# A change to a kernel

A Trainium2 kernel in raw Bass. Each change is traced through the code before it is run; then its result is given, and at the end why.

## The inputs

From the reference program:

~~~python
D_MODEL = 1024
BATCH = 1
SEQ = 512
DEPTH = 2
GRID_W = 64
CTX_LEN = 256
HEAD_DIM = 64
GQA_Q_HEADS = 8
GQA_KV_HEADS = 2
GQA_GROUP = GQA_Q_HEADS // GQA_KV_HEADS
DIFF_HEADS = 4
DIFF_V_DIM = 2 * HEAD_DIM
CONV_CH = 512
CONV_WIDTH = 31
D_FF = -(-8 * D_MODEL // (3 * 256)) * 256
Q_BLOCK = 128
ROPE_THETA = 10000.0
EPS = 1e-6
ATTN_SCALE = HEAD_DIM ** -0.5
GQA_Q_W = GQA_Q_HEADS * HEAD_DIM
GQA_KV_W = GQA_KV_HEADS * HEAD_DIM
DIFF_QK_W = DIFF_HEADS * 2 * HEAD_DIM
DIFF_V_W = DIFF_HEADS * DIFF_V_DIM
CONV_IN_W = 2 * CONV_CH
IN_WIDTHS = (GQA_Q_W, GQA_KV_W, GQA_KV_W, DIFF_QK_W, DIFF_QK_W, DIFF_V_W, CONV_IN_W)
D_IN = sum(IN_WIDTHS)
IN_OFFSETS = tuple(int(v) for v in np.cumsum(IN_WIDTHS)[:-1])
N_BRANCH = 3
kernel_name = "hybrid_gqa_diffattn_conformer_prefix_dit"
~~~

The reference program's inputs, by name, type and shape:

~~~text
x: float32 [1, 512, 1024]
c: float32 [1, 1024]
ctx: float32 [1, 256, 1024]
c_ctx: float32 [1024]
w_mod: float32 [2, 1024, 6144]
b_mod: float32 [2, 6144]
g_norm1: float32 [2, 1024]
w_in: float32 [2, 1024, 3328]
w_gate: float32 [2, 1024, 3072]
b_gate: float32 [2, 3072]
g_q_gqa: float32 [2, 64]
g_k_gqa: float32 [2, 64]
g_q_diff: float32 [2, 64]
g_k_diff: float32 [2, 64]
lambda_q1: float32 [2, 64]
lambda_k1: float32 [2, 64]
lambda_q2: float32 [2, 64]
lambda_k2: float32 [2, 64]
g_subln: float32 [2, 128]
w_dw: float32 [2, 31, 512]
b_dw: float32 [2, 512]
g_conv_ln: float32 [2, 512]
b_conv_ln: float32 [2, 512]
w_a: float32 [2, 512, 1024]
w_b: float32 [2, 512, 1024]
w_c: float32 [2, 512, 1024]
w_out: float32 [2, 1024, 1024]
g_norm2: float32 [2, 1024]
w_ffn_in: float32 [2, 1024, 5632]
w_ffn_out: float32 [2, 2816, 1024]
~~~

## The kernel

This version passes the check below. Parts that the changes do not touch are left out, as marked.

~~~python
from contextlib import ExitStack, contextmanager
import math
import numpy as np
import concourse.bass as bass
from concourse import mybir
F32 = mybir.dt.float32
F32R = mybir.dt.float32r
ALU = mybir.AluOpType
ACT = mybir.ActivationFunctionType
AX_X = mybir.AxisListType.X
P = 128
D = 1024
KC = D // P
DEPTH = 2
LAT, CTX = 512, 256
TOK = LAT + CTX
# ... lines 17 to 20 left out
CONV_CH, TAPS = 512, 31
CC = CONV_CH // P
# ... lines 23 to 27 left out
HEADS = 8
# ... lines 29 to 36 left out
OPENING = [6, 4]
# ... lines 38 to 40 left out
SLOTS, STAGES = 3, 2
EARLY = 4
# ... lines 43 to 47 left out
MOD_GROUP = 256
# ... lines 49 to 52 left out
STREAMS = [2, 2, 2, 1, 1, 1, 1]
# ... lines 54 to 58 left out
TURNED = [0, 1, 2, 6, 3, 4, 5]
RAW_SLOTS = 4
SOON = [SH2, SC2]
# ... lines 62 to 64 left out
V_BMOD = V_C + KC * 2
# ... lines 66 to 69 left out
V_BDW = V_GSUB + DEPTH
# ... lines 71 to 74 left out
K_COS, K_SIN, K_ONES, K_BLOCK, K_ID = 0, LAT, 2 * LAT, 2 * LAT + P, 2 * LAT + 2 * P
# ... lines 76 to 79 left out
    def at(self, name, off=0):
        v = self.n.get(name, 0) + off
        for i, per in self.loops:
            if per.get(name):
                v = i * per[name] + v
        return v
    def pair(self, name, off=0):
        return self.banks[name][self.n.get(name, 0) + off]
    def step(self, name, k=1):
        self.n[name] = self.n.get(name, 0) + k
# ... lines 90 to 97 left out
def merge_order(l):
    half = lambda q, here=True: [("mod", q, None)] if l == 0 and here else []
    order = [("gate", 0, j) for j in range(EARLY)]
    for b in range(2):
        for j in range(KC):
            here = b == 0 and j >= EARLY
            order += half(0, here) + ([("gate", b, j)] if b or j >= EARLY else [])
            order += half(1, here) + [("branch", b, j)]
    order += [("gate", 2, j) for j in AHEAD[l]] + [("gate", 2, 0)]
    for j in range(KC):
        order += ([("gate", 2, j)] if j and j not in AHEAD[l] else []) + [("branch", 2, j)]
    return order
def weight_tiles(upto=None):
    w = []
    for l in range(DEPTH):
        w += [KC * P] * 26
        if l == upto:
            return w
        w += [CC * P if kind == "branch" else KC * P for kind, _, _ in merge_order(l)]
        w += [KC * P] * KC
        for g, (_, n) in enumerate(GROUPS):
            w += [KC * P] * (2 * n) + [n * P] * KC
    return w
# ... lines 121 to 132 left out
def build(nc, xT, vecs, consts, wdw, w_mod, w_in, w_gate, w_br, w_out, w_fi, w_fo, out):
    x_next = nc.dram_tensor("x_next", (P, KC, LAT), F32).ap()
    with ExitStack() as ctx:
# ... lines 136 to 138 left out
        def S(name):
            if name not in sems:
                sems[name] = ctx.enter_context(nc.semaphore("s_" + name))
            return sems[name]
# ... lines 143 to 148 left out
        WHI = sb("WHI", [P, SLOTS, KC * P], F32R)
        WLO = sb("WLO", [P, SLOTS, KC * P], F32R)
        STG = sb("STG", [P, STAGES, KC * P], F32)
        with nc.sbuf_tensor("UNDERX", [P, 4 * TOK], F32), nc.sbuf_tensor("XP", [P, 2 * 6 * 256], F32R) as XP:
            pass
        X = sb("X", [P, KC, TOK], F32)
        M = sb("M", [P, KC * TOK], F32)
        U = sb("U", [P, CC * UW], F32)
        G = sb("G", [P, TOK], F32)
        T = sb("T", [P, TOK], F32)
        R = sb("R", [P, TOK], F32)
        V = sb("V", [P, V_LAM], F32)
        K = sb("K", [P, CONSTS], F32)
        WDW = sb("WDW", [P, DEPTH, CC, 4 * TAPS4], F32)
        MOD = sb("MOD", [P, DEPTH, 6, KC, 2], F32)
        A = sb("A", [P, DEPTH, 2, KC, 2], F32)
        SCX = sb("SCX", [P, 4 * KC + P - 4], F32R)
        NEGLAM = sb("NEGLAM", [P, DEPTH], F32)
        GS = sb("GS", [P, DEPTH], F32)
        EC = sb("EC", [P, 4], F32)
        SC = sb("SC", [P, KC, 2], F32)
        NM = sb("NM", [P, 4], F32)
        L = sb("L", [P, 4], F32)
        RL = sb("RL", [P, 4], F32)
        RLN = sb("RLN", [P, 2], F32)
        v4 = lambda t, o, a, b: t[:, o:o + a * b].rearrange("p (a b) -> p a b", b=b)
        cat = lambda t, k, n=TOK: v4(t, k * n, 1, n)[:, 0, :]
        QB = RB[:, 0:4 * TOK].rearrange("p (b s t) -> p b s t", b=2, s=2)
        KB = RB[:, 4 * TOK:8 * TOK].rearrange("p (b s t) -> p b s t", b=2, s=2)
        VB = RB[:, 8 * TOK:12 * TOK].rearrange("p (b s k d) -> p b s k d", b=2, s=2, k=6)
        PT = RB[:, 12 * TOK:16 * TOK].rearrange("p (s k q) -> p s k q", s=2, k=6)
        PTS = [[PT[:, s] for s in range(2)],
# ... lines 181 to 183 left out
        VGM = RB[:, 8 * TOK:10 * TOK].rearrange("p (k m c) -> p k m c", k=6, m=2)
        pairs = lambda t: t[:, 0:3 * P].rearrange("p (k m d) -> p k m d", k=3, m=2)
        BR = RB[:, :].rearrange("p (s k t) -> p s k t", s=2, k=KC)
# ... lines 187 to 190 left out
        PR = M[:, 0:4 * TOK].rearrange("p (n t) -> p n t", n=4)
# ... lines 192 to 202 left out
        SOON_SUM = [[soon(6), soon(12)], [soon(15), soon(18)]]
        GV = [[t[:, o + D * i:o + D * (i + 1)] for i in range(n)]
# ... lines 205 to 207 left out
        ONES, BLOCK, IDENT = (K[:, o:o + P] for o in (K_ONES, K_BLOCK, K_ID))
        ps = lambda n, w: ctx.enter_context(nc.psum_tensor(n, [P, w], F32))
        acc = [ps("acc0", 512), ps("acc1", 512)]
        aux = [ps("aux0", 512), ps("aux1", 512)]
        sco = [ps("sco0", 1024), ps("sco1", 1024)]
        def n_tok(l):
            return TOK if l == 0 else LAT
        def ranges(l, wide):
            if l == 0:
                return [(0, 384), (384, 384)]
            return [(0, LAT), (LAT, CTX)] if wide else [(0, LAT)]
        def blocks(l):
            return [(0, 0), (256, 0)] + ([(LAT, 4)] if l == 0 else [])
        def qtiles(l):
# ... lines 222 to 227 stand in the diff
        nb = lambda l: len(blocks(l))
        kind_of = lambda j: "gqa" if j < 4 else "diff" if j < HEADS else "gate"
        kv_buffer = lambda j: 0 if j < 4 else (j - 3) % 2
        grouped_pair = lambda item: item[0] < 4 and item[1] % 2
        def attention_items(l):
            return [(j, i, q, k0) for j in range(HEADS) for i, (q, k0, _) in enumerate(qtiles(l))]
        def next_tiles(l, j):
            wide, slim = ranges(l, True), ranges(l, False)
            if j == HEADS:
                return [(f"m{i}", slim) for i in range(EARLY)]
# ... lines 238 to 241 left out
        def slot_ends(l, j):
            fill, done, out, total = slot_steps(l, j), 0, [], OPENING[l] if j == 1 else 0
            ends = [(name, r, r == len(rngs) - 1) for name, rngs in next_tiles(l, j) for r in range(len(rngs))]
            for n in fill:
                total += n
                out.append(ends[done:total // KC])
# ... lines 248 to 253 stand in the diff
            pieces = [len(stream_pieces(0, n_tok(k))) for k in range(DEPTH)]
            return 4 * sum(pieces[:l]) + max(0, j - 4) * pieces[l]
        def qk_count(l, j):
            return 13 * l + (2 + j if j < 4 else 5 + 2 * (j - 3))
        def raws(l, counts, g, i):
            order = [(a, b) for a in range(len(GROUPS)) for b in [("up", f) for f in range(GROUPS[a][1])] + [("down", j) for j in range(KC)]]
            table = {"up": RAW_UP, "down": RAW_DOWN}
            done = sum(table[kind][a][b] for a, (kind, b) in order[:order.index((g, (counts, i)))])
            return range(done, done + table[counts][g][i]) if l == 0 else range(0)
        def raws_upto(tiles):
            ends, done = [], 0
            for a, (_, n) in enumerate(GROUPS):
                for kind, b, w in [("up", f, 2) for f in range(n)] + [("down", j, 1) for j in range(KC)]:
# ... lines 267 to 274 stand in the diff
            return sco[i % 2][:, o:o + 2 * KC].rearrange("p (k s) -> p k s", s=2)
        def paired(l, j):
# ... lines 277 to 279 left out
        def madds(l, b, j):
            return 1 + sum(2 * KC * nr(k) for k in range(l)) + ((b - 1) * KC + j + 1) * nr(l)
        def ahead_store(l, j, a, w):
            if l:
                return X[:, AHEAD[l].index(j), a:a + w]
# ... lines 285 to 290 left out
        def wait_read(eng, c, kind, *backs):
            for back in backs:
                b, n = c.pair(kind, -back)
                eng.wait_ge(S(f"{kind}_free{b}"), n + 2)
# ... lines 295 to 317 left out
        at = {}
        tile_end = []
        tile_width = weight_tiles()
        block = ctx.enter_context(nc.Block())
        @block.sync
        def _(sp):
# ... lines 324 to 423 left out
        def _(pool):
            c = Counts(banks)
            def split(n):
                t = c.at("tile")
                s, g = t % SLOTS, t % STAGES
                for h, (a, w) in enumerate(halves(n)):
                    pool.wait_ge(S("w_hi"), 2 * t + h + 1)
# ... lines 431 to 436 stand in the diff
            nc.gpsimd.memset(WDW[:, :, :, TAPS:4 * TAPS4], 0.0).then_inc(S("wdw_zero"), 1)
            nc.gpsimd.memset(SCX[:, :].bitcast(F32), 0.0).then_inc(S("scx_zero"), 1)
            nc.gpsimd.memset(MOD[:, 1, :, :, :], 0.0).then_inc(S("mod_zero"), 1)
            nc.gpsimd.memset(T[:, :], 0.0).then_inc(S("t_zero"), 1)
# ... lines 441 to 453 stand in the diff
                    if c.at("tile") == hi:
                        pool.wait_ge(S("w_split"), 2 * hi)
                    split(CC * P if kind == "branch" else KC * P)
                for _ in c.repeat(pool, 4, per_out(l)):
                    for s in range(2):
                        split(KC * P)
                for g, (k0, n) in enumerate(GROUPS):
                    for f in range(n):
                        for s in range(2):
                            split(KC * P)
# ... lines 464 to 466 left out
        def _(pe):
# ... lines 468 to 478 left out
            def close_acc(mm, b):
                mm.then_inc(S("acc_full"), 1)
# ... lines 481 to 504 left out
            def tile(kn, moving, rngs, ready=None, between=None, name=None, where=None, gate=False):
                s = c.at("tile") % SLOTS
                where = where or (len(rngs) - 1, kn // 2)
                for n, (a, w) in enumerate(rngs):
                    dst = open_aux() if gate else open_acc()
                    for k in range(kn):
# ... lines 511 to 516 left out
                        mm = product(dst[:, 0:w], WHI[:, s, k * P:(k + 1) * P], WLO[:, s, k * P:(k + 1) * P],
# ... lines 518 to 525 left out
            def tile_pair(rngs, others, ready, name, other, sem="h_ready", lag=0):
# ... lines 527 to 529 left out
                for step in range(KC + lag):
                    for n, k in enumerate((step, step - lag)):
# ... lines 532 to 538 left out
                        for i, (dst, (a, w)) in enumerate(zip(odsts, others) if n else zip(dsts, rngs)):
                            mm = product(dst[:, 0:w], WHI[:, s, k * P:(k + 1) * P], WLO[:, s, k * P:(k + 1) * P],
# ... lines 541 to 556 left out
            def branch_tile(l, b, j, between=None):
                tile(CC, lambda s, k: PAIR[:, HOME[4 * (b % 2) + k], s, :], ranges(l, False), name=(l, b, j, "br"),
                     ready=("bsplit", 8 * l + 4 * b) if b < 2 else ("c_split", CC * l), between=between)
# ... lines 560 to 569 left out
            def tile_chunks(name, rngs):
                s = c.at("tile") % SLOTS
                for n, (a, w) in enumerate(rngs):
                    dst = open_acc()
                    for k in range(KC):
                        if n == 0 and k in (0, KC // 2):
                            wait_half(k // (KC // 2))
                        mm = product(dst[:, 0:w], WHI[:, s, k * P:(k + 1) * P], WLO[:, s, k * P:(k + 1) * P],
# ... lines 578 to 585 left out
            def mod_half(q):
# ... lines 587 to 591 left out
                for k in range(4):
                    if k % 2 == 0:
                        wait_half(k // 2)
                    for w in (WHI, WLO):
                        mm = nc.tensor.matmul(sco[0][:, row:row + MOD_GROUP], SCX[:, 4 * (4 * q + k):4 * (4 * q + k) + P],
                                              w[:, s, k * MOD_GROUP:(k + 1) * MOD_GROUP],
                                              start=(q == k == 0 and w is WHI), stop=(q == 1 and k == 3 and w is WLO))
                mm.then_inc(S("mod_full"), 1)
# ... lines 600 to 603 left out
            def turn_mod():
# ... lines 605 to 609 left out
                for k in range(2):
                    t = nc.tensor.transpose(sco[1][:, 4 * k:4 * k + 4], MROW[g % 2][:, k * P:(k + 1) * P], IDENT[0:4, 0:4])
                t.then_inc(S("mod_turned"), 1)
            def turn_soon(n):
# ... lines 614 to 628 stand in the diff
                                              start=True, stop=True)
# ... lines 630 to 636 stand in the diff
                wait_free("acc", *uses)
                for i in range(2):
                    dst = open_aux()
                    for k in range(3):
                        t = nc.tensor.transpose(dst[:, k * P:(k + 1) * P], XS[:, 1, (3 * i + k) * P:(3 * i + k + 1) * P], IDENT)
                    at[name, i] = c.at("aux")
                    close_aux(t)
            def scores(l, g, j, q, k0):
# ... lines 645 to 648 left out
                for a, w, o in ([(0, LAT, 0), (LAT, CTX, LAT)] if k0 == 0 else [(LAT, CTX, 0)]):
                    for n, (x, y) in enumerate(((0, 0), (0, 1), (1, 0))):
                        for m in range(2):
                            h = slice(m * HEAD, m * HEAD + HEAD)
                            mm = nc.tensor.matmul(sco[m][:, o:o + w], QB[h, j % 2, x, q:q + P], KB[h, kv, y, a:a + w],
                                                  start=n == 0, stop=n == 2)
# ... lines 655 to 663 stand in the diff
                    for n, k in enumerate(part):
                        t = nc.tensor.transpose(dst[:, n * P:(n + 1) * P], PR[:, slot, (k - k0) * P:(k - k0 + 1) * P], IDENT)
                    at[name, i] = c.at("aux")
                    close_aux(t)
            def weigh(name, j, g, k0, turned):
# ... lines 669 to 671 left out
                for k in range(k0, 6):
                    mm = product(dst[:, 0:256], VB[:, kv, 0, k, :], VB[:, kv, 1, k, :],
# ... lines 674 to 676 left out
            def weigh_map(l, g, k0, m):
                wait_free("aux", *(at[(l, e, m), p] for e in (g - 1, g) for p in range(2 if k0 == 0 else 1)))
                dst = open_acc()
                for k in range(k0, 6):
                    for s in range(2):
                        mm = nc.tensor.matmul(dst[:, 0:256], VGM[:, k, m, :], PTS[m][s][:, k, :],
# ... lines 683 to 689 left out
            def attention(l):
                items = attention_items(l)
# ... lines 692 to 696 left out
                def slot(j, s):
                    for _ in range(slot_steps(l, j + 1)[s]):
                        next(chunks)
                    if j + 1 == HEADS:
                        return
                    ends = last_slots(l, j + 1)
                    uses = lambda t: [at[(l, j + 1, t), r] for r in range(len(dict(next_tiles(l, j + 1))[t]))]
                    if s == ends["q"] + 1:
                        head_sums(0, n, (l, j + 1, "qs"), uses("q"))
                    if j + 1 >= 4 and s == ends["k"] + 1:
                        head_sums(1, TOK, (l, j + 1, "ks"), uses("k"))
                    if j + 1 >= 4 and s == ends["v"] + 1:
                        turn_v((l, j + 1, "vt"), uses("v"))
                if l:
                    pe.wait_ge(S("col_sum"), len(LATER))
                scores(l, 0, *items[0][0:1], *items[0][2:4])
                chunks = project(1)
                for _ in range(OPENING[l]):
                    next(chunks)
                for g, (j, i, q, k0) in enumerate(items):
                    if i == 0 and j:
                        chunks = project(j + 1)
# ... lines 719 to 730 stand in the diff
                        wait_free("aux", *(at[(l, 0 if j < 4 else j, "vt"), a] for a in range(2)))
                    if j >= 4 and i % 2:
                        weigh((l, g, "o"), j, g, k0, [at[(l, e, 0), p] for e in (g - 1, g) for p in range(parts(k0))])
                    slot(j, 2 * i + 1)
                    if grouped_pair((j, i)):
                        weigh_map(l, g, k0, 0)
                sub_sums((l, g, "ss"), at[l, g, "o"])
                at["attention", l] = dict(c.n)
            def norm_sums(n, src):
                for a, w in halves(n):
# ... lines 741 to 758 left out
            def first_rows(n):
# ... lines 760 to 762 left out
                for k in range(KC):
                    mm = nc.tensor.matmul(sco[0][0:2, 512 * (n % 2):512 * (n % 2) + MOD_GROUP], SC[:, k, :],
# ... lines 765 to 860 left out
        def _(act):
            c = Counts(banks)
            split = Counts(banks)
# ... lines 864 to 875 left out
            def hi():
                t = split.at("tile")
                if t == len(tile_width):
                    return
                s, g, n = t % SLOTS, t % STAGES, tile_width[t]
                if t >= SLOTS:
                    name, value = tile_end[t - SLOTS]
                    act.wait_ge(S(name), value)
                for h, (a, w) in enumerate(halves(n)):
                    act.wait_ge(S(f"w_load{g}_{h}"), t // STAGES * 16 + 16)
                    nc.scalar.activation(WHI[:, s, a:a + w], STG[:, g, a:a + w], ACT.Copy).then_inc(S("w_hi"), 1)
                split.step("tile")
            def fn(dst, src, f, sem=None, **kw):
                ins = nc.scalar.activation(dst, src, f, **kw)
                if sem:
                    ins.then_inc(S(sem), 1)
# ... lines 892 to 900 left out
            def evac_norm(l, p, use, a, w, g, kind="acc"):
                b = take(use) if kind == "acc" else take_aux(use)
                src = (acc if kind == "acc" else aux)[b][:, 0:w]
                gain = V_GQK + 4 * l + g
                fn(XG[:, p, a:a + w], src, ACT.Identity, scale=V[:, gain:gain + 1], bias=EC[:, 2:3], sem="xgw")
                fn(XS[:, p, a:a + w], src, ACT.Square, sem=f"{kind}_free{b}")
            def norm_factor(name, n, is_q):
# ... lines 908 to 914 stand in the diff
                       bias=EC[:, 1:2] if is_q else EC[:, 0:1], sem=f"aux_free{b}")
                    act.wait_ge(S(f"aux_free{b}"), banks["aux"][u][1] + 2)
# ... lines 917 to 924 left out
            def values_hi(name, kv):
                for i in range(2):
# ... lines 927 to 929 left out
                    else:
                        fn(VB[:, kv, 0, 3 * i:3 * i + 3, :], v4(aux[b], 0, 3, P), ACT.Copy, sem="vhi")
# ... lines 932 to 938 left out
            def exp(m, g, k0):
                slot = 2 * (g % 2) + m
                n = TOK if k0 == 0 else CTX
                act.wait_ge(S(f"max{m}"), c.at(f"sc{m}") + 1)
                fn(PR[:, slot, 0:n], sco[m][:, 0:n], ACT.Exp, bias=NM[:, slot:slot + 1], accum_out=L[:, slot:slot + 1], sem="exp" if m else "exp0")
# ... lines 944 to 948 left out
            def turned_hi(name, dst, col, k0):
                for i in range(2 if k0 == 0 else 1):
# ... lines 951 to 953 left out
                    fn(dst[0][:, kk, col:col + P], v4(aux[b], 0, m, P), ACT.Copy, sem="pth")
            def sub_factor(l, g):
# ... lines 956 to 958 left out
                fn(o, aux[b][:, 0:256], ACT.Ln, scale=1.0 / P, bias=EC[:, 0:1], sem=f"aux_free{b}")
# ... lines 960 to 971 left out
            def conv_bias(l, ch):
                if l == 0:
                    act.wait_ge(S("bsplit"), min(ch + 2, 4) + (ch == 3))
                fn(XC(l, ch), like(l, COS) if l else U[:, 0:conv_width(l)], ACT.Identity, scale=EC[:, 2:3],
                   bias=V[:, V_BDW + CC * l + ch:V_BDW + CC * l + ch + 1], sem="cbias")
# ... lines 977 to 983 stand in the diff
                            a, w = rngs[t][r]
                            i = int(t[1:])
                            if i == r == 0:
                                act.wait_ge(S("qk"), qk_count(l, HEADS - 1))
                                act.wait_ge(S("glu"), glu_count(l, HEADS))
                            evac_gate(l, 0, i, at[(l, j, t), r], MM[:, 4 + i, a:a + w], a, w)
                            if done and i < EARLY - 1:
                                hi()
                        return
                    ends, last = slot_ends(l, j), last_slots(l, j)
# ... lines 994 to 999 left out
                    for t, r, done in ends[s]:
# ... lines 1001 to 1012 left out
                        else:
                            if r == 0:
                                act.wait_ge(S("qk"), qk_count(l, j) - 1)
                            evac_copy(XG[:, 1, a:a + w], u, w)
                            if done:
# ... lines 1018 to 1024 stand in the diff
                    if j >= 4 and s == last["k"] + 1:
                        norm_factor((l, j, "ks"), TOK, False)
# ... lines 1027 to 1030 left out
                for g, (j, i, q, k0) in enumerate(items):
                    after = items[g + 1] if g + 1 < len(items) else None
                    turned_hi((l, g, 0), PTS[0], P * (i % 2), k0)
# ... lines 1034 to 1044 stand in the diff
                    elif i % 2:
                        b = take(at[l, g, "o"])
                        fn(X[:, j, q - P:q + P], acc[b][:, 0:256], ACT.Copy, sem="oraw")
                        fn(OSQ, acc[b][:, 0:256], ACT.Square, sem=f"acc_free{b}")
                    if g and items[g - 1][0] >= 4 and items[g - 1][1] % 2:
                        sub_factor(l, g - 1)
                    if j >= 4:
                        slot(j + 1, 2 * i + 1)
# ... lines 1053 to 1065 left out
            def mod_row():
# ... lines 1067 to 1070 left out
                fn(MROW[g % 2], sco[0][0:4, 512 * (g % 2):512 * (g % 2) + MOD_GROUP], ACT.Copy, sem="mod_row")
# ... lines 1072 to 1076 left out
            def square_out(l, j, n):
                for i in range(nr(l)):
                    kind = "aux" if j else "acc"
# ... lines 1080 to 1332 left out
        def _(dve):
# ... lines 1334 to 1339 left out
            def own(name, ins, k=1):
                ins.then_inc(S(name), 1)
                c.step(name)
                dve.wait_ge(S(name), c.at(name))
            def tt(dst, a, b, op):
                return nc.vector.tensor_tensor(dst, a, b, op)
# ... lines 1346 to 1364 left out
            def normed_lo(dst, p, n):
                c.step("qhi")
                dve.wait_ge(S("qhi"), c.at("qhi"))
                tt(dst[:, 1, 0:n], XG[:, p, 0:n], dst[:, 0, 0:n].bitcast(F32), ALU.subtract).then_inc(S("qk"), 1)
            def values_lo(name, kv):
                for i in range(2):
                    b, _ = banks["aux"][at[name, i]]
# ... lines 1372 to 1377 left out
                    tt(lo, x, h.bitcast(F32), ALU.subtract).then_inc(S(f"aux_free{b}"), 1)
            def maximum(m, g, k0):
                slot = 2 * (g % 2) + m
                n = TOK if k0 == 0 else CTX
                dve.wait_ge(S(f"scored{m}"), c.at(f"sc{m}") + 1)
                nc.vector.tensor_reduce(NM[:, slot:slot + 1], sco[m][:, 0:n], AX_X, ALU.max, negate=True).then_inc(S(f"max{m}"), 1)
                c.step(f"sc{m}")
            def turned_lo(name, dst, col, k0):
                for i in range(2 if k0 == 0 else 1):
                    b, _ = banks["aux"][at[name, i]]
# ... lines 1388 to 1391 left out
                    tt(dst[1][:, kk, col:col + P], v4(aux[b], 0, m, P), dst[0][:, kk, col:col + P].bitcast(F32),
                       ALU.subtract).then_inc(S(f"aux_free{b}"), 1)
            def grouped_sum(l, g, j, q, m):
                b, _ = banks["acc"][at[l, g, "o", m]]
                c.step("glo")
                dve.wait_ge(S("glo"), c.at("glo"))
                rows = slice(m * HEAD, m * HEAD + HEAD)
# ... lines 1399 to 1410 stand in the diff
                dve.wait_ge(S("exp0"), c.at("sc0"))
                own("recip", nc.vector.reciprocal(RL[:, s:s + 1], L[:, s:s + 1]))
                nc.vector.tensor_scalar(PR[:, s, 0:n], PR[:, s, 0:n], RL[:, s:s + 1], None, ALU.mult).then_inc(S("pa"), 1)
                c.step("pa")
                dve.wait_ge(S("exp"), c.at("sc1"))
                own("recip", nc.vector.reciprocal(RL[:, s + 1:s + 2], L[:, s + 1:s + 2]))
                own("rl", tt(RLN[:, g % 2:g % 2 + 1], RL[:, s + 1:s + 2], NEGLAM[:, l:l + 1], ALU.mult))
                dve.wait_ge(S("pa"), c.at("pa"))
                nc.vector.scalar_tensor_tensor(PR[:, s, 0:n], PR[:, s + 1, 0:n], RLN[:, g % 2:g % 2 + 1], PR[:, s, 0:n],
                                               ALU.mult, ALU.add).then_inc(S("pn"), 1)
            def sub_norm(l, g, j, q):
# ... lines 1422 to 1424 left out
                nc.vector.scalar_tensor_tensor(o, o, GS[:, l:l + 1], ORS[:, g // 2 % 2, :], ALU.mult, ALU.mult).then_inc(S("od"), 1)
            def gate_conv(l, ch):
                c.step("sig")
                dve.wait_ge(S("sig"), c.at("sig"))
                for s, o, m in conv_pieces(0, n_tok(l)):
                    u = U[:, ch * UW + PAD + o:ch * UW + PAD + o + m]
                    tt(u, u, XG[:, 1, s:s + m], ALU.mult).then_inc(S("glu"), 1)
            def branch_lo(l, k):
# ... lines 1433 to 1435 left out
                tt(PAIR[:, HOME[k], 1, 0:n], X[:, k, 0:n], PAIR[:, HOME[k], 0, 0:n].bitcast(F32), ALU.subtract).then_inc(S("bsplit"), 1)
# ... lines 1437 to 1459 left out
            def attention(l):
                items = attention_items(l)
                n = n_tok(l)
                def slot(j, s):
                    if j == HEADS:
                        return
                    last = last_slots(l, j)
                    uses = lambda t: [at[(l, j, t), r] for r in range(len(dict(next_tiles(l, j))[t]))]
                    if j >= 4 and s == last["k"] + 1:
                        rope(1, uses("k"))
                    if s == last["q"] + 1:
                        rope(0, uses("q"))
                    if j >= 4 and s == last["k"] + 2:
                        normed(1, TOK)
                    if s == last["q"] + 2:
                        normed(0, n)
                    if j >= 4 and s == last["k"] + 3:
                        normed_lo(KB[:, kv_buffer(j), :, :], 1, TOK)
                    if s == last["q"] + 3:
                        normed_lo(QB[:, j % 2, :, :], 0, n)
                    if j >= 4 and s == last["v"] + 1:
                        values_lo((l, j, "vt"), kv_buffer(j))
                    if j >= 4 and s == last["g"]:
                        gate_conv(l, j - 4)
# ... lines 1484 to 1486 left out
                for g, (j, i, q, k0) in enumerate(items):
                    after = items[g + 1] if g + 1 < len(items) else None
                    if after:
                        maximum(0, g + 1, after[3])
# ... lines 1491 to 1498 stand in the diff
                        gqa_probs(g + 1, after[3])
                    elif after:
# ... lines 1501 to 1506 stand in the diff
                        sub_norm(l, g - 1, items[g - 1][0], items[g - 1][2])
                    front, behind = HEAD_TAPS[l][j][i] if j in HEAD_TAPS[l] else (0, 0)
                    conv_taps(l, front)
                    slot(j + 1, 2 * i + 1)
                    if grouped_pair((j, i)):
                        grouped_sum(l, g, j, q, 0)
                    conv_taps(l, behind)
                    if j == HEADS - 1:
# ... lines 1515 to 1521 left out
            def mod_group(g):
# ... lines 1523 to 1526 left out
                bias = V[:, bass.ds(g * 4 + V_BMOD, 4)].rearrange("p (k s) -> p k s", s=2)
                tt(dst, src[:, :, 0:2], bias, ALU.add).then_inc(S("mod_part"), 1)
                dve.wait_ge(S("mod_part"), c.at("mod"))
                tt(dst, src[:, :, 2:4], dst, ALU.add).then_inc(S("mod_sum"), 1)
            def weigh_raw(i):
                n, k = divmod(i, KC)
                dve.wait_ge(S(f"raw{i % RAW_SLOTS}"), 16 * (i // RAW_SLOTS) + 16)
                if k == 0 and n in (2, 4, 5, 6):
                    dve.wait_ge(S("col_full"), {2: 1, 4: 2, 5: 2, 6: 3}[n])
                w = RAW[i % RAW_SLOTS]
                for u in range(2):
# ... lines 1538 to 1541 left out
                    if k == 0:
                        nc.vector.tensor_scalar(dst, src, gain, None, ALU.mult).then_inc(S("gv"), 1)
                    else:
                        dve.wait_ge(S("gv"), 2 * (i - 1) + u + 1)
                        nc.vector.scalar_tensor_tensor(dst, src, gain, dst, ALU.mult, ALU.add).then_inc(S("gv"), 1)
            def weigh_soon(i):
                n, k = divmod(i, KC)
                slots = SOON_SLOTS[n]
                dve.wait_ge(S(f"soon{n}_{k % slots}"), 16 * (k // slots) + 16)
                for u in range(2):
                    src, dst, gain = SOON_RAW[n][k % slots], SOON_SUM[n][u], SC[:, k, u:u + 1]
                    if k == 0:
                        nc.vector.tensor_scalar(dst, src, gain, None, ALU.mult).then_inc(S("soon_w"), 1)
                    else:
                        dve.wait_ge(S("soon_w"), 2 * (i - 1) + u + 1)
                        nc.vector.scalar_tensor_tensor(dst, src, gain, dst, ALU.mult, ALU.add).then_inc(S("soon_w"), 1)
# ... lines 1558 to 1569 stand in the diff
                dve.wait_ge(S("f_turned"), n + 1)
                tt(MOD1[:, g * 4:g * 4 + 4], sco[1][:, 512 * (n % 2):512 * (n % 2) + 4], V[:, V_BMOD + g * 4:V_BMOD + g * 4 + 4],
                   ALU.add).then_inc(S("f_sum"), 1)
            def first_gain(i):
                ks = slice(2 * i, 2 * i + 2)
                dve.wait_ge(S("f_sum"), 2 * i + 2)
                nc.vector.scalar_tensor_tensor(A[:, 0, 0, ks, :], MOD[:, 0, SC1, ks, :], 1.0, v4(V, V_G, KC, 2)[:, ks, :],
                                               ALU.add, ALU.mult).then_inc(S("f_gain"), 1)
            def gained(l, k, j, n):
                for a, w, s in norm_parts(n):
# ... lines 1580 to 1582 left out
                    nc.vector.scalar_tensor_tensor(MM[:, j, a:a + w], X[:, j, a:a + w], A[:, l, k, j, s:s + 1], R[:, a:a + w],
                                                   ALU.mult, ALU.mult).then_inc(S("ngm"), 1)
            def gained_lo(l, k, j, n):
                pieces = norm_parts(n)
                for i, (a, w, s) in enumerate(pieces):
# ... lines 1588 to 1590 left out
                    nc.vector.scalar_tensor_tensor(H[:, 1, j, a:a + w], MM[:, j, a:a + w], sh, H[:, 0, j, a:a + w].bitcast(F32),
                                                   ALU.add, ALU.subtract).then_inc(S("h_ready" if i == len(pieces) - 1 else "h_part"), 1)
            def norm(l, k, n):
                if (l, k) != (0, 0):
                    dve.wait_ge(S("mod_sum"), c.at("mod") + 1)
                    dve.wait_ge(S("soon_sum"), len(SOON))
                    if l:
                        dve.wait_ge(S("col_sum"), 7 if k else 3)
                    nc.vector.scalar_tensor_tensor(
                        A[:, l, k, :, :], MOD[:, l, SC1 if k == 0 else SC2, :, :], 1.0,
                        v4(V, V_G + (2 * l + k) * KC * 2, KC, 2), ALU.add, ALU.mult).then_inc(S("mod_gain"), 1)
# ... lines 1602 to 1638 left out
            def residual(l, j, rngs, part, paired=False):
                for i, (a, w) in enumerate(rngs):
# ... lines 1641 to 1646 left out
                    kind, src = ("aux", aux[b]) if paired else ("acc", acc[b])
# ... lines 1648 to 1688 left out
            for l in range(DEPTH):
# ... lines 1690 to 1773 left out
                for ch in range(CC):
                    for i, (a, w) in enumerate(conv_halves(l)):
# ... lines 1776 to 1779 left out
                        ins = nc.vector.scalar_tensor_tensor(o, acc[b_][:, 0:w], -1.0 / CONV_CH, o, ALU.mult, ALU.add)
# ... lines 1781 to 1784 left out
                for ch in range(1, CC):
                    dve.wait_ge(S("lsq"), CC * l + ch + 1)
                    ins = tt(US(l, 0), US(l, 0), US(l, ch), ALU.add)
# ... lines 1788 to 1825 left out
                for g, (k0, m) in enumerate(GROUPS):
                    for f in range(m):
                        c.step("acc", nr(l))
                        for i, (a, w) in enumerate(slim):
# ... lines 1830 to 1845 left out
                            ins = tt(BR[:, 1, f, a:a + w], T[:, a:a + w], BR[:, 0, f, a:a + w].bitcast(F32), ALU.subtract)
# ... lines 1847 to 1868 left out
def kernel(**inputs):
# ... lines 1870 to 1922 left out
    ins = {k: nc.dram_tensor("in_" + k, v.shape, F32, kind="ExternalInput").ap() for k, v in arrays.items()}
# ... lines 1924 to 1928 left out
~~~

## The check

Each version is built for the chip and then run in the instruction-level simulator with its race detector on. The run must end, and the outputs must be finite and agree with the reference within bounds. A version can fail by a data race, a semaphore race, a deadlock, NaN or inf, wrong values, a read of memory that it has not written, or a refusal by the build. The simulator fills memory that was never written with NaN and refuses most reads of bytes that still belong to an earlier tile. The race detector takes semaphore waits and drains, with what follows from them, as order. Queue order serves between TensorE's matmuls and transposes, except in the row-tile case below; on another engine it does not order a compute instruction's write after an earlier compute instruction's read, whatever the distance. It also counts as data races, when nothing orders them, two engines on one PSUM bank and 32-partition quadrant, reads included; two matmuls from different row tiles of one tiling mode into one bank and quadrant; and two Pool instructions in which different Q7 cores both read or both write the same 16 partitions, the cores being counted from each operand's start partition. A wait on an engine's compute instruction covers its earlier compute instructions. Most reads of SBUF or PSUM bytes last written under another tensor's name are refused, padding included.

## Change 1, to the kernel above

~~~diff
--- before.py
+++ after.py
@@ -222,6 +222,8 @@
             return [(q, k0, n) for n, (c0, k0) in enumerate(blocks(l)) for q in (c0, c0 + 128)]
         def halves(n):
             return [(0, n // 2), (n // 2, n // 2)]
+        def sum_parts(n):
+            return halves(n) if n == TOK else [(0, n)]
         def norm_parts(n):
             return [(0, LAT, 0), (LAT, CTX, 1)] if n == TOK else [(a, w, 0) for a, w in halves(n)]
         nr = lambda l: len(ranges(l, False))
@@ -248,6 +250,8 @@
                 done = total // KC
             assert done == len(ends) and total == KC * done
             return out
+        def slot_tiles(l, j, s):
+            return sum(done and (j < HEADS or int(t[1:]) < EARLY - 1) for t, _, done in slot_ends(l, j)[s])
         def last_slots(l, j):
             return {name: s for s, ends in enumerate(slot_ends(l, j)) for name, _, last in ends if last}
         def glu_count(l, j):
@@ -267,8 +271,8 @@
                     done += w
                     ends.append((done, raws(0, kind, a, b).stop))
             return max([i for end, i in ends if end + RAW_LAG <= tiles], default=0)
-        def soon_cols(n):
-            return sco[n][:, 512:512 + 2 * KC].rearrange("p (k s) -> p k s", s=2)
+        def turned_whole(n):
+            return TURNED.index(n) < 4
         def turned_cols(n):
             i = TURNED.index(n)
             o = 512 * (i // 2 % 2)
@@ -431,6 +435,25 @@
                     nc.gpsimd.tensor_tensor(WLO[:, s, a:a + w], STG[:, g, a:a + w], WHI[:, s, a:a + w].bitcast(F32),
                                             ALU.subtract).then_inc(S("w_split"), 1)
                 c.step("tile")
+            def scale_probs(g, k0):
+                n = TOK if k0 == 0 else CTX
+                for m in range(2):
+                    s = 2 * (g % 2) + m
+                    c.step("recip")
+                    pool.wait_ge(S("recip"), c.at("recip"))
+                    nc.gpsimd.tensor_scalar(PR[:, s, 0:n], PR[:, s, 0:n], RL[:, s:s + 1], None, ALU.mult).then_inc(S("pg"), 1)
+            def attention(l):
+                items = attention_items(l)
+                for _ in range(len(weight_tiles(l)) - 26 + 4 + SLOTS - c.at("tile")):
+                    split(KC * P)
+                scale_probs(0, 0)
+                for g, (j, i, q, k0) in enumerate(items):
+                    if g + 1 < len(items) and items[g + 1][0] < 4:
+                        scale_probs(g + 1, items[g + 1][3])
+                    for s in (2 * i, 2 * i + 1):
+                        for _ in range(slot_tiles(l, j + 1, s)):
+                            split(tile_width[c.at("tile")])
+                c.step("recip", 2 * sum(item[0] >= 4 for item in items))
             nc.gpsimd.memset(EC[:, 0:1], EPS).then_inc(S("ec"), 1)
             nc.gpsimd.memset(EC[:, 1:2], HEAD * EPS).then_inc(S("ec"), 1)
             nc.gpsimd.memset(EC[:, 2:3], 0.0).then_inc(S("ec"), 1)
@@ -441,13 +464,14 @@
             pool.wait_ge(S("lam_mul"), 4)
             nc.gpsimd.memset(U[:, :], 0.0).then_inc(S("u_zero"), 1)
             for l in range(DEPTH):
-                for t in range(26):
+                for t in range(4 + SLOTS if l == 0 else 4):
                     split(KC * P)
                     if l and t == 2:
                         pool.wait_ge(S("col_full"), len(LATER))
                         nc.gpsimd.memset(U[:, :], 0.0).then_inc(S("u_zero"), 1)
+                attention(l)
                 lo, hi = near_tiles(l)
-                for kind, _, _ in merge_order(l):
+                for kind, _, _ in merge_order(l)[c.at("tile") - len(weight_tiles(l)):]:
                     if lo <= c.at("tile") < hi:
                         c.step("tile")
                         continue
@@ -614,15 +638,23 @@
                 pe.wait_ge(S("soon_w"), 2 * KC * (n + 1))
                 if n == 0:
                     pe.wait_ge(S("mod_sum"), 1 + c.at("turn"))
-                for k in range(KC):
-                    for s in range(2):
-                        mm = nc.tensor.matmul(soon_cols(n)[:, k, s:s + 1], SOON_SUM[n][s][:, k * P:(k + 1) * P], ONES[:, 0:1],
-                                              start=True, stop=True)
-                mm.then_inc(S("soon_full"), 1)
+                else:
+                    pe.wait_ge(S("soon_sum"), n)
+                for s in range(2):
+                    for k in range(KC):
+                        t = nc.tensor.transpose(sco[s][:, k * P:(k + 1) * P], SOON_SUM[n][s][:, k * P:(k + 1) * P], IDENT)
+                t.then_inc(S("soon_full"), 1)
             def turn_cols(n):
                 pe.wait_ge(S("gv"), 2 * KC * (n + 1))
-                if TURNED.index(n) >= 4:
-                    pe.wait_ge(S("col_sum"), TURNED.index(n) - 3)
+                if turned_whole(n):
+                    if TURNED.index(n):
+                        pe.wait_ge(S("col_sum"), TURNED.index(n))
+                    for s in range(STREAMS[n]):
+                        for k in range(KC):
+                            t = nc.tensor.transpose(sco[s][:, k * P:(k + 1) * P], GV[n][s][:, k * P:(k + 1) * P], IDENT)
+                    t.then_inc(S("col_full"), 1)
+                    return
+                pe.wait_ge(S("col_sum"), 4)
                 for k in range(KC):
                     for s in range(STREAMS[n]):
                         mm = nc.tensor.matmul(turned_cols(n)[:, k, s:s + 1], GV[n][s][:, k * P:(k + 1) * P], ONES[:, 0:1],
@@ -630,7 +662,7 @@
                 mm.then_inc(S("col_full"), 1)
             def head_sums(p, n, name, uses, kind="acc"):
                 wait_free(kind, *uses)
-                for i, (a, w) in enumerate(halves(n)):
+                for i, (a, w) in enumerate(sum_parts(n)):
                     at[name, i] = c.at("aux")
                     close_aux(nc.tensor.matmul(open_aux()[:, 0:w], BLOCK, XS[:, p, a:a + w], start=True, stop=True))
             def turn_v(name, uses):
@@ -655,9 +687,9 @@
                             if n == 2 and (k0 or a):
                                 mm.then_inc(S(f"scored{m}"), 1)
                 c.step("sc")
-            def turn_probs(name, slot, k0):
-                c.step("pn")
-                pe.wait_ge(S("pn"), c.at("pn"))
+            def turn_probs(name, slot, k0, ready):
+                c.step(ready)
+                pe.wait_ge(S(ready), c.at(ready))
                 ks = list(range(k0, 6))
                 for i, part in enumerate([ks[0:3], ks[3:6]] if k0 == 0 else [ks]):
                     dst = open_aux()
@@ -719,12 +751,12 @@
                     after = items[g + 1] if g + 1 < len(items) else None
                     if after:
                         scores(l, g + 1, after[0], after[2], after[3])
-                    turn_probs((l, g, 0), 2 * (g % 2), k0)
+                    turn_probs((l, g, 0), 2 * (g % 2), k0, "pg" if j < 4 else "pn")
+                    slot(j, 2 * i)
                     if g and grouped_pair(items[g - 1]):
                         weigh_map(l, g - 1, items[g - 1][3], 1)
-                    slot(j, 2 * i)
                     if j < 4:
-                        turn_probs((l, g, 1), 2 * (g % 2) + 1, k0)
+                        turn_probs((l, g, 1), 2 * (g % 2) + 1, k0, "pg")
                     if g and items[g - 1][0] >= 4 and items[g - 1][1] % 2:
                         sub_sums((l, g - 1, "ss"), at[l, g - 1, "o"])
                     if i == 0:
@@ -908,7 +940,7 @@
                 if c.at("factor"):
                     act.wait_ge(S("y"), c.at("factor"))
                 c.step("factor")
-                for i, (a, w) in enumerate(halves(n)):
+                for i, (a, w) in enumerate(sum_parts(n)):
                     u = at[name, i]
                     b = take_aux(u)
                     fn(R[:, a:a + w], aux[b][:, 0:w], ACT.Ln, scale=1.0 if is_q else 1.0 / HEAD,
@@ -977,7 +1009,7 @@
             def attention(l):
                 items = attention_items(l)
                 n = n_tok(l)
-                def slot(j, s):
+                def slot(j, s, later=False):
                     if j == HEADS:
                         rngs = dict(next_tiles(l, j))
                         for t, r, done in slot_ends(l, j)[s]:
@@ -1018,7 +1050,7 @@
                                 act.wait_ge(S(f"acc_free{banks['acc'][u][0]}"), banks["acc"][u][1] + 2)
                                 fn(XG[:, 1, 0:n], XG[:, 1, 0:n], ACT.Sigmoid, sem="sig")
                                 exp_set()
-                        if done:
+                        if done and not later:
                             hi()
                     if s == last["q"] + 1:
                         norm_factor((l, j, "qs"), n, True)
@@ -1034,11 +1066,13 @@
                     if after:
                         exp(0, g + 1, after[3])
                         exp(1, g + 1, after[3])
+                    slot(j + 1, 2 * i, j < 4)
                     if g and grouped_pair(items[g - 1]):
                         grouped_lo(l, g - 1, items[g - 1][0], items[g - 1][2], 1)
-                    slot(j + 1, 2 * i)
                     if j < 4:
                         turned_hi((l, g, 1), PTS[1], P * (i % 2), k0)
+                        for _ in range(slot_tiles(l, j + 1, 2 * i)):
+                            hi()
                         slot(j + 1, 2 * i + 1)
                         if i % 2:
                             grouped_lo(l, g, j, q, 0)
@@ -1399,12 +1433,11 @@
                 o = X[rows, j, q - P:q + P]
                 tt(o, o, acc[b][rows, 0:256], ALU.add).then_inc(S(f"acc_free{b}"), 1)
             def gqa_probs(g, k0):
-                n = TOK if k0 == 0 else CTX
                 for m in range(2):
                     s = 2 * (g % 2) + m
                     dve.wait_ge(S("exp" if m else "exp0"), c.at("sc0"))
-                    own("recip", nc.vector.reciprocal(RL[:, s:s + 1], L[:, s:s + 1]))
-                    nc.vector.tensor_scalar(PR[:, s, 0:n], PR[:, s, 0:n], RL[:, s:s + 1], None, ALU.mult).then_inc(S("pn"), 1)
+                    nc.vector.reciprocal(RL[:, s:s + 1], L[:, s:s + 1]).then_inc(S("recip"), 1)
+                    c.step("recip")
             def diff_probs(l, g, k0):
                 s = 2 * (g % 2)
                 n = TOK if k0 == 0 else CTX
@@ -1491,8 +1524,6 @@
                     turned_lo((l, g, 0), PTS[0], P * (i % 2), k0)
                     if after:
                         maximum(1, g + 1, after[3])
-                    if g and grouped_pair(items[g - 1]):
-                        grouped_sum(l, g - 1, items[g - 1][0], items[g - 1][2], 1)
                     if j < 4:
                         slot(j + 1, 2 * i)
                     if after and after[0] < 4:
@@ -1501,6 +1532,8 @@
                         diff_probs(l, g + 1, after[3])
                     if j >= 4:
                         slot(j + 1, 2 * i)
+                    if g and grouped_pair(items[g - 1]):
+                        grouped_sum(l, g - 1, items[g - 1][0], items[g - 1][2], 1)
                     if j < 4:
                         turned_lo((l, g, 1), PTS[1], P * (i % 2), k0)
                     if g and items[g - 1][0] >= 4 and items[g - 1][1] % 2:
@@ -1558,12 +1591,22 @@
             def soon_sum(n):
                 dve.wait_ge(S("soon_full"), n + 1)
                 bias = V[:, V_BMOD:V_G].rearrange("p (l a k s) -> p l a k s", l=DEPTH, a=6, s=2)[:, 0, SOON[n], :, :]
-                tt(MOD[:, 0, SOON[n], :, :], soon_cols(n), bias, ALU.add).then_inc(S("soon_sum"), 1)
+                dst = MOD[:, 0, SOON[n], :, :]
+                for s in range(2):
+                    ins = nc.vector.tensor_reduce(dst[:, :, s], v4(sco[s], 0, KC, P), AX_X, ALU.add)
+                    ins.then_inc(S("soon_cols"), 1)
+                dve.wait_ge(S("soon_cols"), 2 * n + 2)
+                tt(dst, dst, bias, ALU.add).then_inc(S("soon_sum"), 1)
             def col_sum(n):
                 l, part = LATER[n]
                 dve.wait_ge(S("col_full"), TURNED.index(n) + 1)
                 dst = MOD[:, l, part, :, 0:STREAMS[n]]
                 bias = V[:, V_BMOD:V_G].rearrange("p (l a k s) -> p l a k s", l=DEPTH, a=6, s=2)[:, l, part, :, 0:STREAMS[n]]
+                if turned_whole(n):
+                    for s in range(STREAMS[n]):
+                        own("col_part", nc.vector.tensor_reduce(dst[:, :, s], v4(sco[s], 0, KC, P), AX_X, ALU.add))
+                    tt(dst, dst, bias, ALU.add).then_inc(S("col_sum"), 1)
+                    return
                 tt(dst, turned_cols(n)[:, :, 0:STREAMS[n]], bias, ALU.add).then_inc(S("col_sum"), 1)
             def first_sum(n):
                 g = first[n]
~~~

### Trace

1. Hunks in order.
- `sum_parts`: one 512-wide part when n is 512, else two halves.
- `slot_tiles`: weight tiles ended in a slot.
- `turned_whole` replaces `soon_cols`; columns with TURNED index 0 to 3 use whole `sco` tensors.
- Pool gains `scale_probs` (PR, RL, semaphores `recip`, `pg`) and an `attention` that interleaves splits.
- The Pool main loop shortens its splits and slices `merge_order`.
- `turn_soon` and `turn_cols` become eight 128-wide transposes per stream into `sco[s]`, with waits on `soon_sum` and `col_sum`.
- `head_sums` and `norm_factor` use `sum_parts`.
- `turn_probs` takes a semaphore name; `weigh_map(g-1, 1)` moves behind `slot(j, 2*i)`.
- ACT: hi() calls of an even slot are delayed while j < 4; `grouped_lo` moves behind the slot.
- DVE: `gqa_probs` only takes reciprocals; `grouped_sum` moves; `soon_sum` and `col_sum` reduce, then add bias (`soon_cols`, `col_part`).

2. Head sums. Layer 1 q has n = 512: one matmul of 512 fp32, exactly 2 KiB, one bank, the legal maximum. k has n = 768: two of 384. Both producer and the printed consumer loop over `sum_parts(n)` and look up `at[name, i]`. Eight q heads in layer 1 each use one aux bank fewer, so aux parity over the layer is unchanged.

3. Pool operand legality. PR is a view of M, fp32 in SBUF; RL is a [P,1] SBUF operand. No PSUM is touched. Each core reads and writes its own 16 partitions, in place. Nothing here crosses cores.

4. `recip` counts. A grouped item gives two increments, a diff item two through `own`. Pool steps once per m and waits, for item 0 on 1 and 2, for item 1 on 3 and 4. At the end it adds `2 * sum(item[0] >= 4 ...)`: layer 0 has 6 query tiles, so 4*6*2 = 48 on both sides of the split, 96 in all. DVE emits 96. Only DVE increments it. `pg` rises by two per grouped item and PE steps it twice; `pn` is left with one per diff item and one PE step each.

5. Does Pool see the right PR and RL? DVE waits on `exp0` or `exp` before the reciprocal, and Pool waits on `recip`, so ACT's PR write and DVE's RL write are both ordered before it. PE waits on `pg` before transposing.

6. Without the DVE wait, can the reuse two items later overtake Pool? `exp(m, g+1)` uses the slot of g-1. It waits on `max`, which waits on `scored`, from PE scores of g+1. Those are issued after `turn_probs((l, g-1, 1), ...)`, which waited on `pg`. The PSUM page of the Trainium skill states that matmuls complete in program order. Hence Pool's read of RL and write of PR at g-1 precede ACT's new PR and L, and DVE's next reciprocal. The same chain covers the L read, since `pg` follows `recip`.

7. Could Pool's opening splits block `scale_probs(0, 0)`? Seven tiles, 0 to 6, are split first. Split 6 needs ACT's hi(6), which waits on `tile_end[3]`. If tile 3 belonged to project(1), PE would sit in `turn_probs` waiting on `pg`: a cycle. The tile list of `next_tiles` is left out. Counting: if four tiles precede attention, 22 remain, plus three from `EARLY - 1`. ACT has then issued 3 + 4 + 22 + 3 = 32 and Pool 7 + 25 = 32. With three preceding tiles ACT has 3 + 3 + 23 + 3 = 32 but Pool 7 + 26 = 33. The `u_zero` memset after t == 2 also fits a fourth, conv, tile before attention. The printed numbers favour four, where the cycle does not exist. Layer 1: range(26 - 26 + 7 - 4) relative to the base gives three, the same state.

8. Steady state. Before item g Pool has split three tiles beyond those completed. DVE `slot(j+1, 2*i)` precedes `gqa_probs(g+1)`, so at worst `scale_probs(g+1)` depends on PE's even slot, which may use tiles C to C+2. A slot would have to end three tiles to need more. In a layer-1 diff head under that list, q, k, v and g take 48 steps over 8 slots, about 6 each, under one tile. Delayed hi() calls only concern tiles beyond C+2; PE's `turn_probs(g, 1)` stands before its odd slot, so ACT reaches them.

9. Merge slice. Tile 32 minus 26 skips 6 entries; widths inside attention come from `tile_width`, so layer 1's 512-wide branch at index 31 is right. The bounds from `near_tiles` are left out; a low bound of 32 or more is needed and cannot be shown.

10. Moved `weigh_map(g-1, 1)`. It still precedes `turn_probs((l, g, 1), ...)`, so ACT's overwrite of PTS[1] comes after it through aux. PE, ACT and DVE all now take the slot first and this acc bank second. At j = 4, VB buffer 1 is filled, while VGM lies in buffer 0, which is rewritten in later slots of head 5. DVE frees `turn_v`'s aux banks in its slot. No crossed order appears.

11. Transposes. Each writes 128 fp32, four to a bank, 1024 in `sco[s]`. Out[col, row] summed over rows equals the former product with ones. `v4(sco[s], 0, KC, P)` reduced on X gives [P, 8], the shape of `dst[:, :, s]`. The bias add waits on `soon_cols` 2 or 4, or on `col_part`.

12. Are the `sco` banks free? `turn_soon(0)` waits on `mod_sum`; the eight mod halves sit in the early merge. `turn_soon(1)` waits on `soon_sum` 1. `turn_cols(0)` has no such wait, but its `gv` needs DVE work; `norm` waits on `soon_sum` 2 beforehand if, as RAW_UP suggests, raws run in the feed-forward part. Indices 1 to 3 wait on `col_sum` 1 to 3; indices 4, 5, 6 wait on 4 and take separate banks. The next scores wait on `len(LATER)`.

13. Can the new `col_sum` waits form a cycle? `weigh_raw` waits on `col_full` 2 at n = 4 and 3 at n = 6. PE's third turn needs `col_sum` 2, so DVE must issue its second `col_sum` before group 6. Those call sites are left out; no printed line shows the bad order.

14. Weighing. No printed line yields a certain fault. The riskiest new access is Pool's in-place scaling of PR with RL, closed by `pool.wait_ge(S("recip"), c.at("recip"))` and PE's wait on `pg`. The remaining risk is a deadlock from unseen placement (steps 7, 9, 13). The forecast is a pass.

Verdict before the run: it passes the check (chance of passing: 75 in 100).

### Result

The version passed the check. It also gave the right result on a Trainium2 chip.

## Why change 1 passed

A near version failed with a data race:

~~~text
RaceCondition: Single-core race (core 0)
READ(STG) without proper synchronization with prior op WRITE(STG) that updates s_w_load0_1 to 256, but this READ only waited on s_w_load0_1 >= 240. The prior op is SDMA packets on HWDGE queue of SP (qSPDynamicHW) engines 0,1,2,3,4,5,6,7,8,9,10,11,12,13,14,15 (#75 on engine 0).
Prior Instruction I-185 :  SP DMACopy wait:S[s_w_split]>=58 out=[dt.float32@STG_set+256:[[2048, 128], [1, 256]]] in=[dt.float32@in_w_br_set+256:[[512, 128], [1, 256]]] queue=qSPDynamicHW mode=Copy oob_is_err=True cce_op=AluOpType.bypass single_packet=False ant_dge_precooked=True  update:S[s_w_load0_1]+=16
[cut]
~~~

From that version to this one:

~~~diff
--- before.py
+++ after.py
@@ -453,5 +453,5 @@
                     for s in (2 * i, 2 * i + 1):
                         for _ in range(slot_tiles(l, j + 1, s)):
-                            split(KC * P)
+                            split(tile_width[c.at("tile")])
                 c.step("recip", 2 * sum(item[0] >= 4 for item in items))
             nc.gpsimd.memset(EC[:, 0:1], EPS).then_inc(S("ec"), 1)
@@ -472,7 +472,5 @@
                 attention(l)
                 lo, hi = near_tiles(l)
-                while c.at("tile") < len(weight_tiles(l)) + EARLY:
-                    split(KC * P)
-                for kind, _, _ in merge_order(l)[EARLY:]:
+                for kind, _, _ in merge_order(l)[c.at("tile") - len(weight_tiles(l)):]:
                     if lo <= c.at("tile") < hi:
                         c.step("tile")
~~~

The easiest place to break was the bookkeeping for weight tiles that Pool now splits inside attention. With the trace's count, Pool leaves layer 0's attention at tile 32. `merge_order(0)` opens with four gates, tiles 26 to 29, so tiles 30 and 31 are branch tiles only 512 wide. `split(tile_width[c.at("tile")])` gives them halves of 256 columns, each read after `w_hi` covers the same half's load.

The near version used `split(KC * P)` there. Its message shows the load of tile 30: `in_w_br`, `STG_set+256`, 256 columns, raising `s_w_load0_1` to 256 = 16 * 15 + 16. With 1024 columns, Pool's first half is 0 to 511. It waits on `w_hi` 61, which covers only half 0, yet it reads columns 256 to 511 of half 1. The message does not name the reader; Pool's split is likely.

The slice `merge_order(l)[c.at("tile") - len(weight_tiles(l)):]` then resumes at entry 6. The near version's `merge_order(l)[EARLY:]` would resume at entry 4 and split two tiles too many (not run). That tile 30 was reached inside attention agrees with a count above 30. The rule that a read must wait for the load of its bytes comes from the message and the check.

The trace in hindsight. The forecast was right. Step 9 decided it, with the width lookup and the slice, though it named only "layer 1's 512-wide branch at index 31". Indices 30 and 31 are branches in both layers, and the near run failed at layer 0's tile 30. Step 14 ranked the scaling of PR as the riskiest access; the near run shows that the tile widths also were.

Recounted: 48 + 48 = 96 `recip` increments, and 7 + 25 = 32 Pool tiles if four tiles precede attention.

Step 7 (tile list), step 9 (`near_tiles`), step 12 (placement of the raws) and step 13 (call sites) rested on left-out lines. The pass settles that none of them deadlocks or races in the simulator; the chip run gave the right result.

To carry over. When tile work moves from a loop of one fixed width into a loop driven by a running counter, list the width of every tile index the new loop reaches, and check that the following loop resumes at exactly that counter.
